# A change to a kernel

A Trainium2 kernel in raw Bass. Each change is traced through the code before it is run; then its result is given, and at the end why.

## The inputs

From the reference program:

~~~python
D_MODEL = 1024
BATCH = 1
SEQ = 512
DEPTH = 1
D_MIX = D_MODEL
RWKV_WIDTH = D_MIX // 2
RWKV_HEAD_DIM = 64
RWKV_HEADS = RWKV_WIDTH // RWKV_HEAD_DIM
DECAY_LORA = 64
ICLR_LORA = 64
GATE_LORA = 128
GLA_V_WIDTH = D_MIX - RWKV_WIDTH
GLA_HEADS = 4
GLA_DV = GLA_V_WIDTH // GLA_HEADS
GLA_DK = GLA_DV // 2
GLA_K_WIDTH = GLA_HEADS * GLA_DK
GLA_GATE_LORA = 16
GLA_TAU = 16.0
GLA_CHUNK = 16
N_GROUPS = 4
EXPERTS_PER_GROUP = 8
N_EXPERTS = N_GROUPS * EXPERTS_PER_GROUP
TOP_K = 2
D_EXPERT = 512
MOE_BLOCK = 128
RMS_EPS = 1e-6
RWKV_GN_EPS = 64e-5
RWKV_SPLITS = (RWKV_WIDTH, RWKV_WIDTH, RWKV_WIDTH, DECAY_LORA, DECAY_LORA, ICLR_LORA, ICLR_LORA, GATE_LORA)
GLA_SPLITS = (GLA_K_WIDTH, GLA_K_WIDTH, GLA_V_WIDTH, GLA_GATE_LORA, GLA_GATE_LORA, GLA_V_WIDTH)
RWKV_COLS = sum(RWKV_SPLITS)
D_IN_PROJ = RWKV_COLS + sum(GLA_SPLITS)
DEPTH_2 = 2
GRID_W = 64
CTX_LEN = 256
N_EVEN = (DEPTH_2 + 1) // 2
N_ODD = DEPTH_2 // 2
RNN_WIDTH = D_MODEL // 2
LRU_HEADS = 8
LRU_C = 8.0
def setup_inputs(seed=0):
    out = dict(first_inputs(seed))
    for name, value in second_inputs(seed + 1).items():
        if name != "x":
            out[name + "_2"] = value
    return out
def setup_inputs(seed=0):
    import zlib
    import numpy as np
    out = dict(_drawn_inputs(seed))
    spreads = {}
    factors = {'rw_a0_f': 2.746,
     'rw_a0_b': 2.721,
     'rw_ln_b': 4.363,
     'moe_b_coarse': 6.249,
     'moe_b_fine': 4.809,
     'conv_a_b_2': 3.578,
     'lru_br_2': 64.0,
     'lru_bi_2': 40.948,
     'conv_b_b_2': 8.0,
     'filt_freq_2': 2.812,
     'cf_b1_2': 8.0,
     'cf_dw_b_2': 8.0,
     'cf_ln_g_2': 2.759,
     'cf_ln_b_2': 32.71,
     'cf_b2_2': 24.053,
     'rw_w2_f': 3.108,
     'rw_w2_b': 2.674,
     'norm2_g_2': 2.678}
    for name, (base, spread) in spreads.items():
        noise = np.random.default_rng([zlib.crc32(name.encode()), seed]).standard_normal(out[name].shape)
        drawn = base * np.exp(spread * noise) if base else spread * noise
        out[name] = jnp.asarray(drawn.astype(out[name].dtype))
    for name, factor in factors.items():
        out[name] = (out[name] * factor).astype(out[name].dtype)
    return out
~~~

## The kernel

This version passes the check below. Parts that the changes do not touch are left out, as marked.

~~~python
import math
from contextlib import ExitStack
import numpy as np
import concourse.bass as bass
from concourse import mybir
ALU = mybir.AluOpType
ACT = mybir.ActivationFunctionType
F32 = mybir.dt.float32
F32R = mybir.dt.float32r
I32 = mybir.dt.int32
U32 = mybir.dt.uint32
AX = mybir.AxisListType
P = 128
D = 1024
KD = D // P
T = 512
KT = T // P
RMS_EPS = 1e-6
RW = 512
CT = RW // P
# ... lines 21 to 29 left out
RW_CHUNK, RW_LEVELS = 64, 6
# ... lines 31 to 71 left out
        self.sem, self.n = sem, 0
    def up(self, by=1):
        self.n += by
        return self.sem, by
class Since:
    def __init__(self, counter, ahead=0):
        self.counter, self.base = counter, counter.n + ahead
    def up(self, by=1):
        return self.counter.up(by)
    def at(self, n):
        return self.counter.sem, self.base + n
# ... lines 83 to 96 left out
    def put(name, v, rows=P):
# ... lines 98 to 138 left out
    tok, to = row % RW_CHUNK, np.arange(RW_CHUNK)[None, :]
# ... lines 140 to 150 left out
    cols.add("reset", np.tile(np.arange(T) % RW_CHUNK != 0, (P, 1)))
# ... lines 152 to 166 left out
def build(nc, A, out, vec_at, const_at):
    ctx = ExitStack()
    with ctx:
# ... lines 170 to 172 left out
        def sbuf(stack, name, shape, dt=F32):
            names[name] = names.get(name, 0) + 1
            if names[name] > 1:
                name = f"{name}_{names[name]}"
            return stack.enter_context(nc.sbuf_tensor("s_" + name, shape, dt))
        def place(name, at, shape, dt=F32):
            names[name] = names.get(name, 0) + 1
            return nc.alloc_sbuf_tensor_at(f"s_{name}_{names[name]}", shape, dt, offset=at)
        ps = ctx.enter_context(nc.psum_tensor("ps", [P, 8, 512], F32))
# ... lines 182 to 187 left out
        ident, ones, head_ones, before, spread = (table(n, P) for n in ("ident", "ones", "head_ones", "before", "spread"))
        slots, experts, overflows = table("slots", SLOTS), table("experts", N_EXP1), table("overflows", N_OVER)
        first4, first8 = table("first4", 4), table("first8", 8)
        def vcol(name, k, n=1):
            at = vec_at[name] + k
            return vec[:, at:at + n]
        inputs_in = signal("inputs_in")
        mm_done = signal("mm_done")
# ... lines 196 to 199 left out
        dve_out = signal("dve_out")
        act_out = signal("act_out")
# ... lines 202 to 216 left out
        def vlink(ins):
            ins.then_inc(*dve_step.up())
            nc.vector.wait_ge(dve_step.sem, dve_step.n)
# ... lines 220 to 300 left out
        class Modulation:
# ... lines 302 to 325 left out
            def vector(self, dve, first, end):
                for u in range(first, min(end, len(self.jobs))):
                    l, m, which = self.jobs[u]
# ... lines 329 to 352 left out
        def project_first(W, rows, masks, masks_in, parts, proj, gla_q, gla_k, gla_v, gla_gl, gla_og, sums, back, reset, jobs):
            w, spans = w_first, first_spans
            def flat(t):
                return t.rearrange("p c n -> p (c n)")
# ... lines 357 to 370 left out
            ends = {max(i for i, t in enumerate(tiles) if t[0] == u): u for u in range(len(spans))}
            starts = {min(i for i, t in enumerate(tiles) if t[0] == u): u for u in range(len(spans))}
            with ExitStack() as st:
# ... lines 374 to 383 left out
                spare = [flat(proj[:, 2 * t:2 * t + 2, :]) for t in range(KT)]
                warmed, gl_split, squared, ms_done, root_done = (Since(x) for x in (norm_dst, norm_sums_here, norm_squared, norm_ms, norm_root))
                diag_done, turned, x_hi, x_lo = (Since(x) for x in (norm_diag, norm_spread, norm_hi, norm_lo))
                m0, a0, v0, p0 = mm_done.n, act_evac.n, dve_out.n, pool_out.n
# ... lines 388 to 393 left out
                with nc.Block() as block:
# ... lines 395 to 406 left out
                    def _(pool):
                        nc.gpsimd.memset(pad[:], 0.0).then_inc(*pool_out.up())
# ... lines 409 to 447 left out
                    def _(act):
# ... lines 449 to 453 left out
                        for t in range(2, KT):
                            nc.scalar.activation(spare[t], rows[:, t, :], ACT.Square, accum_out=total[:, t:t + 1]).then_inc(*squared.up())
                        act.wait_ge(*ms_done.at(1))
                        nc.scalar.activation(root[:], ms[:], ACT.Sqrt).then_inc(*root_done.up())
                        W.split_hi(act, 0)
                        act.wait_ge(inputs_in.sem, 32)
                        for k in range(KD):
                            act.wait_ge(*turned.at(k + 1))
                            nc.scalar.activation(parts[0][:, k, :], ps[:, k, :], ACT.Copy, scale=vcol("ln1_w", k)).then_inc(*x_hi.up())
                        W.split_hi(act, 1)
                        act.wait_ge(small_here.sem, 48)
                        nc.scalar.activation(gl_parts[0][:], w_gl[:], ACT.Copy).then_inc(*gl_split.up())
# ... lines 466 to 471 left out
                        for i, (u, j, kind, idx) in enumerate(tiles):
                            act.wait_ge(mm_done.sem, m0 + i + 1)
                            src = ps[:, i % 8, :]
                            if kind == "rwkv":
                                if idx >= 3:
                                    act.wait_ge(dve_out.sem, v0 + idx - 2)
                                ins = nc.scalar.activation(pad[:, idx % 3, 1:T + 1], src, ACT.Copy)
                            elif kind == "qk":
                                dst = gla_q if idx < 2 else gla_k
# ... lines 481 to 497 left out
                            if i == z_end:
                                act.wait_ge(act_evac.sem, a0 + i + 1)
                                alink(nc.scalar.activation(flat(back), flat(back), ACT.Exp, scale=-1.0))
                                nc.scalar.activation(flat(back), flat(back), ACT.Ln, bias=1.0).then_inc(gates.sem, 1)
# ... lines 502 to 505 left out
                    def _(dve):
# ... lines 507 to 512 left out
                        dve.wait_ge(*squared.at(2))
# ... lines 514 to 516 left out
                        dve.wait_ge(inputs_in.sem, 32)
                        V.tensor_tensor(diag[:], bcast(ident, KT), rstd[:].unsqueeze(2).to_broadcast([P, KT, P]), ALU.mult).then_inc(*diag_done.up())
                        W.split_lo_unit(dve, 0)
                        for k in range(KD):
                            dve.wait_ge(*x_hi.at(k + 1))
                            V.scalar_tensor_tensor(parts[1][:, k, :], ps[:, k, :], vcol("ln1_w", k), parts[0][:, k, :].bitcast(F32), ALU.mult, ALU.subtract).then_inc(*x_lo.up())
# ... lines 523 to 525 left out
                        V.tensor_tensor(gl_parts[1][:], w_gl[:], gl_parts[0][:].bitcast(F32), ALU.subtract).then_inc(*gl_split.up())
                        for i, (u, j, kind, idx) in enumerate(tiles):
                            if kind == "rwkv":
                                dve.wait_ge(act_evac.sem, a0 + i + 1)
                                p, dst = pad[:, idx % 3, 1:T + 1], proj[:, idx, :]
                                vlink(nc.vector.tensor_tensor(dst, pad[:, idx % 3, 0:T], pad[:, idx % 3, 2:T + 2], ALU.add))
                                vlink(nc.vector.scalar_tensor_tensor(dst, dst, 0.5, p, ALU.mult, ALU.subtract))
                                nc.vector.scalar_tensor_tensor(dst, dst, vcol("rw_mu", idx), p, ALU.mult, ALU.add).then_inc(*dve_out.up())
# ... lines 534 to 536 left out
                                dve.wait_ge(gates.sem, 1)
                                vlink(nc.vector.tensor_tensor(flat(back), flat(back), flat(sums), ALU.add))
                            if i in (z_end + 3, z_end + 4):
                                d = i - z_end - 3
                                way = slice(None, None, -1) if d else slice(None)
                                for c in range(2):
                                    ins = nc.vector.tensor_tensor_scan(sums[:, 2 * d + c, way], reset, back[:, 2 * d + c, way], 0.0, ALU.mult, ALU.add)
                                vlink(ins)
                            if i == z_end + 5:
                                blocks = [x.rearrange("p c (b i) -> p (c b) i", i=GLA_SUB) for x in (back, sums)]
                                mid = blocks[1][:, :, GLA_SUB // 2:GLA_SUB // 2 + 1]
                                nc.vector.tensor_tensor(blocks[0], blocks[1], mid.to_broadcast([P, 4 * T // GLA_SUB, GLA_SUB]), ALU.subtract)
# ... lines 549 to 595 stand in the diff
            v0 = dve_evac.n
            jobs = [(src, dst, n) for src, dst in pairs for n in range(src.shape[2] // P)]
            with nc.Block() as block:
                @block.tensor
                def _(pe):
                    for j, (src, dst, n) in enumerate(jobs):
                        if j >= 8:
                            if j % 2:
                                pe.wait_ge(act_evac.sem, a0 + (j - 8) // 2 + 1)
                            else:
                                pe.wait_ge(dve_evac.sem, v0 + (j - 8) // 2 + 1)
                        n_c = src.shape[1]
                        for c in range(n_c):
                            last = nc.tensor.transpose(ps[:, j % 8, c * P:(c + 1) * P], src[:, c, n * P:(n + 1) * P], ident)
                        last.then_inc(*mm_done.up())
                @block.scalar
                def _(act):
                    for j, (src, dst, n) in enumerate(jobs):
                        if j % 2:
                            act.wait_ge(mm_done.sem, m0 + j + 1)
                            nc.scalar.activation(dst[:, n, :], ps[:, j % 8, 0:src.shape[1] * P], ACT.Copy).then_inc(*act_evac.up())
                @block.vector
                def _(dve):
                    for j, (src, dst, n) in enumerate(jobs):
# ... lines 620 to 709 stand in the diff
            C, N_STEP, BLK, TOP = RW_CHUNK, T // RW_CHUNK, 2 * CT, RW_LEVELS - 1
            qt, rt, kt, bt, tot, v_back = (bufs[n] for n in ("q", "r", "k", "b", "tot", "v_back"))
            X2, Z2, N2, RB2, RK2, S2, vt2, diag2 = (bufs[n] for n in ("X", "Z", "N", "RB", "RK", "S", "v_tok", "diag"))
            U, BT, rhs, sa, b_tok, k_tok = (bufs[n] for n in ("U", "BT", "rhs", "sa", "b_tok", "k_tok"))
            same, strict, incl = masks["same64"], masks["strict64"], masks["incl64"]
            first, first_t = masks["level0"], masks["level0_t"]
            rows = (slice(0, C), slice(C, 2 * C))
            blocks = [(d, c) for d in range(2) for c in range(CT)]
            def level(l):
                return masks["levels"][:, (l - 1) * (C // 2):l * (C // 2)]
            def part(ap, l, which):
                return ap.rearrange("p h (m two b) -> p h m two b", two=2, b=2 ** l)[:, :, :, which, :]
# ... lines 722 to 758 left out
            with ExitStack() as st:
                pe_did, dve_did, act_did, pool_did = (signal("rw_" + n) for n in ("pe", "dve", "act", "pool"))
                later = Modulation(st, side, at=(SCAN_AT["mod_w"], SCAN_AT["mod_silu"]))
                with nc.Block() as block:
                    @block.sync
                    def _(sp):
                        later.load(sp)
# ... lines 766 to 892 left out
                    def _(dve):
                        tt, sided = nc.vector.tensor_tensor, 0
                        dve.wait_ge(pool_did.sem, 1)
                        for i, job in enumerate(jobs):
# ... lines 897 to 900 left out
                            X, Z, N, RB, RK = (x[j % 2] for x in (X2, Z2, N2, RB2, RK2))
# ... lines 902 to 935 left out
        def rwkv_output(proj, y, kd_sum, g2, ahead):
            v_ = proj[:, 8:12, :]
            with ExitStack() as st:
                sq = sbuf(st, "gn_sq", [P, CT, T])
                m0, v0, a0 = mm_done.n, dve_out.n, act_out.n
# ... lines 941 to 943 left out
                    def _(sp):
                        ahead.load(sp, 0, 2)
                    @block.gpsimd
                    def _(pool):
                        ahead.split_lo(pool, 0, 2)
                        ahead.early = True
# ... lines 950 to 967 left out
                    def _(act):
                        ahead.split_hi(act, 0)
                        ahead.split_hi(act, 1)
                        act.wait_ge(dve_out.sem, v0 + CT + 1)
                        nc.scalar.activation(sq[:, 0, :], sq[:, 0, :], ACT.Sqrt).then_inc(*act_out.up())
# ... lines 973 to 992 left out
        def gla_mixer(q, k, v, sums, back, og, o, both):
            NT, C, N, HALF = 2, GLA_CHUNK, GLA_N, GLA_SUB
            limit = math.exp(GLA_CLAMP)
            rows = (slice(0, 64), slice(64, 128))
            def flat(t):
                return t.rearrange("p c n -> p (c n)")
            def way(t, d):
                return t[:, d * NT:(d + 1) * NT, :]
            def chunks(t, d):
                return way(t, d).rearrange("p c (n i) -> p (c n) i", i=C)
            with ExitStack() as st:
                ek, eq, kc, qc = (sbuf(st, "g_" + n, [P, 2 * NT, T]) for n in ("ek", "eq", "kc", "qc"))
                ex = sbuf(st, "g_ex", [P, 2 * NT, N * HALF])
                keys = [sbuf(st, f"g_keys{d}", [P, NT, N, 2 * C]) for d in range(2)]
                last_decay = sbuf(st, "g_last", [P, 2 * NT, N])
                kt = sbuf(st, "g_kt", [P, 2, N, NT, C])
                att = sbuf(st, "g_att", [P, 2, N, NT, C])
                S = sbuf(st, "g_S", [P, 2, N, NT, P])
                sq = sbuf(st, "g_sq", [P, 4, 512])
                on = sbuf(st, "g_on", [P, N, NT, P])
                mean, root, scale = (sbuf(st, "g_" + n, [P, N * NT]) for n in ("mean", "root", "scale"))
                to_end, exped, scaled_k, kt_ps, kt_sb, att_ps, att_sb, u_ps, state, qc_sb = (signal("gla_" + n) for n in ("to_end", "exped", "scaled", "kt_ps", "kt_sb", "att_ps", "att_sb", "u_ps", "state", "qc_sb"))
                o_ps, squared, meaned, rooted, normed, turned = (signal("gla_" + n) for n in ("o_ps", "squared", "meaned", "rooted", "normed", "turned"))
# ... lines 1016 to 1140 left out
                            dve.wait_ge(exped.sem, EXP[(d, "ex")])
# ... lines 1142 to 1195 left out
        route_weights_here = signal("route_weights_here")
        route_zeroed = signal("route_zeroed")
        route_src_hi = signal("route_src_hi")
        route_src_lo = signal("route_src_lo")
        route_shift_done = signal("route_shift_done")
        route_x_based = signal("route_x_based")
        route_x_done = signal("route_x_done")
        route_xw_done = signal("route_xw_done")
        route_sq_done = signal("route_sq_done")
        route_total_done = signal("route_total_done")
        route_bias_here = signal("route_bias_here")
        route_scored = signal("route_scored")
        route_ms_done = signal("route_ms_done")
        route_root_done = signal("route_root_done")
        route_rstd_done = signal("route_rstd_done")
        route_lg_done = signal("route_lg_done")
        route_row_done = signal("route_row_done")
        route_row_out = signal("route_row_out")
        route_row_hi = signal("route_row_hi")
# ... lines 1215 to 1438 left out
                def _(sp):
                    R.sync_weights(sp, A["moe_w_route"], A["moe_b_route"], R.row_bias[0:1, :])
                    R.sync_ring(sp, load_ahead)
                @block.gpsimd
                def _(pool):
                    R.gpsimd(pool)
# ... lines 1445 to 1457 left out
                def _(act):
                    R.scalar_tiles(act)
                    act.wait_ge(dve_out.sem, v0 + 1)
                    nc.scalar.activation(t4[:], t4[:], ACT.Exp).then_inc(*act_out.up())
                    R.scalar_rows(act, 0, 3)
                    act.wait_ge(dve_out.sem, v0 + 2)
                    nc.scalar.activation(col["e2"][:], col["e2"][:], ACT.Exp).then_inc(*act_out.up())
                    R.scalar_rows(act, 3, 2 * KT)
# ... lines 1466 to 1549 left out
                def _(sp):
                    R.sync_weights(sp, A["router_2"][l], A["router_2"][l].rearrange("(p k) e -> p k e", p=P), w_dealt[:])
                    R.sync_ring(sp, load_ahead, True)
                @block.gpsimd
                def _(pool):
                    R.gpsimd(pool)
# ... lines 1556 to 1572 left out
                def _(act):
                    R.scalar_tiles(act)
                    act.wait_ge(dve_out.sem, v0 + 1)
                    nc.scalar.activation(lg[:], lg[:], ACT.Exp).then_inc(*act_out.up())
                    R.scalar_rows(act, 0, 2 * KT)
# ... lines 1578 to 1751 left out
                    def _(pool):
                        nc.gpsimd.memset(Y_hi[:].bitcast(F32), 0.0).then_inc(zeroed.sem, 1)
                        nc.gpsimd.memset(Y_lo[:].bitcast(F32), 0.0).then_inc(zeroed.sem, 1)
                        nc.gpsimd.memset(GT[:].bitcast(F32), 0.0).then_inc(zeroed.sem, 1)
# ... lines 1756 to 1953 left out
                    def _(pool):
                        nc.gpsimd.memset(hid[:], 0.0).then_inc(mm.sem, 1)
                        pool.wait_ge(mm.sem, 1)
                        nc.gpsimd.memset(G[:], 0.0).then_inc(dve_did.sem, 1)
# ... lines 1958 to 2006 left out
                    def _(act):
                        n = blocks(act)
                        with act.If(n > 0):
                            with act.Fori(0, N_OVER) as o:
                                with act.If(o < n):
                                    act.wait_ge(mm.sem, o * NP + p_at["gate"] + 1)
                                    act.wait_ge(dve_did.sem, o * NV + 1)
                                    nc.scalar.activation(hid[0:SLOTS, :], ps[0:SLOTS, 2, :], ACT.Silu).then_inc(silu.sem, 1)
# ... lines 2015 to 2119 left out
                    def _(sp):
                        M.load(sp)
# ... lines 2122 to 2281 left out
                        def scan(j):
                            way = slice(None, None, -1) if j >= CT else slice(None)
                            return V.tensor_tensor_scan(h[:, j, way], r[:, j, way], i_[:, j, way], 0.0, ALU.mult, ALU.add)
# ... lines 2285 to 2345 left out
        def lru_and_filters(xa, gates, rate, start, total, spec, Kc, Ks, at):
# ... lines 2347 to 2372 left out
            with nc.Block() as block:
                @block.sync
                def _(sp):
                    for dst, src in ((z[:], A["hy_z"]), (w1[:], A["filt_w1_2"]), (w2[:], A["filt_w2_2"])):
                        sp.dma_start(dst, src).then_inc(*hidden_in.up(16))
                    for dst, src in ((w3[:], A["filt_w3_2"]), (win[:], A["hy_window"].rearrange("(t p) c -> p t c", p=P)),
                                     (spec[:], A["hy_spectrum"].rearrange("(t p) f -> p t f", p=P))):
                        sp.dma_start(dst, src).then_inc(*tables_in.up(16))
# ... lines 2381 to 2444 left out
                def _(dve):
# ... lines 2446 to 2472 left out
                    def scan(j):
                        dve.wait_ge(pool_out.sem, p0 + j + 1)
                        dve.wait_ge(act_out.sem, a0 + 4 * n_j + j + 1)
                        vlink(V.tensor_tensor(i_[:, j, :], i_[:, j, :], th[:, j, :], ALU.mult))
                        way = slice(None, None, -1) if j >= CT else slice(None)
                        V.tensor_tensor_scan(h[:, j, way], r[:, j, way], i_[:, j, way], start[:, j:j + 1], ALU.mult, ALU.add).then_inc(*dve_out.up())
# ... lines 2479 to 2498 left out
                def _(pool):
                    for j in range(n_j):
                        pool.wait_ge(act_out.sem, a0 + n_j + j + 1)
                        nc.gpsimd.tensor_tensor(i_[:, j, :], i_[:, j, :], xa[:, j % CT, :], ALU.mult).then_inc(*pool_out.up())
                    for c in range(CT):
                        pool.wait_ge(dve_out.sem, v0 + n_j + CT + c + 1)
                        nc.gpsimd.tensor_tensor(h[:, CT + c, :], h[:, CT + c, :], h[:, c, :], ALU.add).then_inc(*pool_out.up())
                        pool.wait_ge(pool_out.sem, p0 + n_j + c + 1)
                        nc.gpsimd.tensor_tensor(total[:, c, :], total[:, c, :], h[:, CT + c, :], ALU.mult)
        def hyena_conv(o, z, to, gates, spec, inv, inv_here, Kc, Ks, ahead, at):
            with ExitStack() as st:
# ... lines 2510 to 2518 left out
                m0, a0, v0, e0 = mm_done.n, act_evac.n, dve_out.n, dve_evac.n
# ... lines 2520 to 2522 left out
                    def _(sp):
                        if not ahead.loaded:
                            sp.dma_start(inv[:], A["hy_inverse"].rearrange("(f p) t -> p f t", p=P)).then_inc(inv_here.sem, 16)
                            ahead.load(sp, 0, 2)
                            ahead.loaded = True
# ... lines 2528 to 2639 left out
        def conformer(W, u, acc, at, shift, ahead, loaded):
# ... lines 2641 to 2649 left out
            squared, in_dst, in_hi, in_lo = (Since(norm_squared), signal("cf_squared_odd")), Since(norm_dst), Since(norm_hi), Since(norm_lo)
            gated, mixed, meaned, centred, ln_squared, ln_scaled = (signal("cf_" + n) for n in ("gated", "mixed", "meaned", "centred", "squared", "scaled"))
            m0, a0, p0 = mm_done.n, act_out.n, pool_out.n
# ... lines 2653 to 2655 left out
            with nc.Block() as block:
                @block.sync
                def _(sp):
                    W.load(sp, loaded)
                    W.all_split(sp)
                    ahead.load(sp, 0, 2)
                @block.gpsimd
                def _(pool):
                    nc.gpsimd.memset(inverse[:], 1.0 / D).then_inc(*pool_out.up())
# ... lines 2665 to 2727 left out
                def _(dve):
# ... lines 2729 to 2745 left out
                    for m in range(KD):
                        dve.wait_ge(act_out.sem, a0 + m + 1)
                        V.scalar_tensor_tensor(u[:, m, :], bank(m, 0), vcol("cf_b1_2", m), sig[:, m % 2, :], ALU.add, ALU.mult).then_inc(gated.sem, 1)
                        W.split_lo_unit(dve, m + 2)
                        dve.wait_ge(gated.sem, m + 1)
# ... lines 2751 to 2759 left out
                    for c in range(KD):
                        V.tensor_tensor(acc[:, c, :], acc[:, c, :], ps[:, MEAN, :], ALU.subtract).then_inc(centred.sem, 1)
# ... lines 2762 to 2766 left out
                    for c in range(KD):
                        V.scalar_tensor_tensor(acc[:, c, :], acc[:, c, :], vcol("cf_ln_g_2", c), L.spread, ALU.mult, ALU.mult).then_inc(ln_scaled.sem, 1)
        def norm_and_store(gain, gain_here):
            with ExitStack() as st:
# ... lines 2771 to 2776 left out
                turned, summed, meaned, rooted, scaled_rows = signal("out_turned"), signal("out_summed"), signal("out_meaned"), signal("out_rooted"), signal("out_scaled")
                s0 = stored.n
                with nc.Block() as block:
                    @block.sync
                    def _(sp):
                        for t in range(KT):
                            sp.wait_ge(scaled_rows.sem, 2 * t + 2)
                            sp.dma_start(out[t * P:(t + 1) * P, :], rows[:, t, :]).then_inc(*stored.up(16))
                        sp.wait_ge(stored.sem, s0 + 16 * KT)
                    @block.tensor
                    def _(pe):
                        for t in range(KT):
                            for half in range(2):
                                for c in range(4):
                                    last = nc.tensor.transpose(ps[:, 2 * t + half, c * P:(c + 1) * P], xT[:, half * 4 + c, t * P:(t + 1) * P], ident)
                                last.then_inc(turned.sem, 1)
                    @block.scalar
                    def _(act):
                        for t in range(KT):
                            for half in range(2):
                                act.wait_ge(turned.sem, 2 * t + half + 1)
                                nc.scalar.activation(square[:, half, :], ps[:, 2 * t + half, :], ACT.Square, accum_out=part[:, t, half:half + 1]).then_inc(summed.sem, 1)
                            act.wait_ge(meaned.sem, t + 1)
                            nc.scalar.activation(root[:, t:t + 1], ms[:, t:t + 1], ACT.Sqrt).then_inc(rooted.sem, 1)
                    @block.vector
                    def _(dve):
                        V = nc.vector
                        dve.wait_ge(gain_here.sem, 16)
                        for t in range(KT):
                            at = slice(t, t + 1)
                            dve.wait_ge(summed.sem, 2 * t + 2)
                            vlink(V.tensor_tensor(ms[:, at], part[:, t, 0:1], part[:, t, 1:2], ALU.add))
                            V.tensor_scalar(ms[:, at], ms[:, at], 1.0 / D, RMS_EPS, ALU.mult, ALU.add).then_inc(meaned.sem, 1)
                            dve.wait_ge(rooted.sem, t + 1)
# ... lines 2811 to 2820 left out
        with ExitStack() as blk1:
            mix = sbuf(blk1, "mix", [P, 2 * CT, T])
            with ExitStack() as mixers:
# ... lines 2824 to 2827 left out
                masks = {n: mk[:, const_at[n] - first_mask:const_at[n] - first_mask + size] for n, size in sizes.items()}
                proj = sbuf(mixers, "proj", [P, 15, T])
                with ExitStack() as gla:
                    gla_q = sbuf(gla, "gla_q", [P, 2, T])
                    gla_k = sbuf(gla, "gla_k", [P, 2, T])
                    gla_v = sbuf(gla, "gla_v", [P, GLA_N, 2, P])
                    gla_gl = sbuf(gla, "gla_gl", [32, T])
                    gla_og = sbuf(gla, "gla_og", [P, CT, T])
                    with ExitStack() as first:
                        rows = mix[:].rearrange("p (t h) n -> p t (h n)", h=2)
                        parts = [sbuf(first, f"h_part{j}", [P, KD, T], F32R) for j in range(2)]
                        W = first_weights(first)
                        project_first(W, rows, mk, A["consts"][:, const_at["base_end"] + 1:], parts, proj, gla_q, gla_k, gla_v, gla_gl, gla_og, mix[:, 0:CT, :], mix[:, CT:2 * CT, :], masks["reset"], [(0, m, 0) for m in range(MOD_COLS)])
                    gla_mixer(gla_q, gla_k, gla_v, mix[:, 0:CT, :], mix[:, CT:2 * CT, :], gla_og, mix[:, CT:2 * CT, :], masks["both64"])
                with ExitStack() as rwkv:
                    w2 = sbuf(rwkv, "w2s", [P, RW])
                    a2 = sbuf(rwkv, "a2s", [P, RW])
# ... lines 2845 to 2856 stand in the diff
                        for n in ("X", "Z", "N", "RB", "RK", "v_tok"):
                            bufs[n] = [old.pop(), old.pop()]
                        for n in ("S", "diag"):
                            bufs[n] = [sbuf(scan, "rw_" + n, [P, 2 * CT, RW_CHUNK]) for _ in range(2)]
                        bufs["U"] = {l: sbuf(scan, "rw_U", [P, 2 * CT, RW_CHUNK]) for l in range(1, RW_LEVELS)}
                        for n in ("BT", "rhs", "sa", "b_tok", "k_tok"):
                            bufs[n] = sbuf(scan, "rw_" + n, [P, 2 * CT, RW_CHUNK])
                        rwkv_scan(bufs, proj[:, 8:12, :], mix[:, 0:CT, :], masks, [(0, m, 1) for m in range(16)] + [(1, m, 0) for m in range(MOD_SCAN)])
                    W = square_weights(FIRST_W_AT, A["w_out"])
                    rwkv_output(proj, mix[:, 0:CT, :], kd_sum, g2, W)
            with ExitStack() as moe:
# ... lines 2868 to 2884 left out
                N = EvenInputs(NORM_AT)
# ... lines 2886 to 2890 left out
        def moe_choice(l, W, src, norm, shift, out_gate, gate, bias=None, load_also=None):
# ... lines 2892 to 2944 left out
    ins = {"vectors": vectors.array(), "consts": consts.array(), "gla_gw2": gw2, "x": a["x"][0], "w_in": a["w_in"][0]}
    for name in ("rw_w2_f", "rw_w2_b", "rw_a2_f", "rw_a2_b", "rw_g2", "w_out"):
        ins[name] = a[name][0]
# ... lines 2948 to 2951 left out
        ins[name] = a[name][0]
# ... lines 2953 to 2955 left out
        ins[name] = a[name][0]
    for name in ("w_mod_2", "router_2", "exp_w1_2", "exp_w3_2", "exp_w2_2"):
        ins[name] = a[name]
# ... lines 2959 to 2969 left out
    ins, vec_at, const_at = layout(inputs)
    nc = bacc.Bacc("TRN2", target_bir_lowering=False, num_devices=1)
    A = {name: nc.dram_tensor(f"in_{name}", v.shape, mybir.dt.from_np(v.dtype), kind="ExternalInput").ap() for name, v in ins.items()}
# ... lines 2973 to 2976 left out
~~~

## The check

Each version is built for the chip and then run in the instruction-level simulator with its race detector on. The run must end, and the outputs must be finite and agree with the reference within bounds. A version can fail by a data race, a semaphore race, a deadlock, NaN or inf, wrong values, a read of memory that it has not written, or a refusal by the build. The simulator fills memory that was never written with NaN and refuses most reads of bytes that still belong to an earlier tile.

## Change 1, to the kernel above

~~~diff
--- before.py
+++ after.py
@@ -549,47 +549,6 @@
                             M.vector(dve, until[i - 1] if i else 0, until[i])
                         M.all_done(dve)
                         finish_modulation(0)
-        def rwkv_keys(proj, kk, w2, a2, g2, lnk):
-            r_, k_, v_ = proj[:, 0:4, :], proj[:, 4:8, :], proj[:, 8:12, :]
-            with ExitStack() as st:
-                sq = sbuf(st, "sq", [P, CT, T])
-                m0, a0, v0, l0 = mm_done.n, act_out.n, dve_out.n, inputs_in.n
-                with nc.Block() as block:
-                    @block.sync
-                    def _(sp):
-                        sp.dma_start(w2[0:64, :], A["rw_w2_f"]).then_inc(*inputs_in.up(16))
-                        sp.dma_start(w2[64:128, :], A["rw_w2_b"]).then_inc(*inputs_in.up(16))
-                        sp.dma_start(a2[0:64, :], A["rw_a2_f"]).then_inc(*inputs_in.up(16))
-                        sp.dma_start(a2[64:128, :], A["rw_a2_b"]).then_inc(*inputs_in.up(16))
-                        sp.dma_start(g2[:], A["rw_g2"]).then_inc(*inputs_in.up(16))
-                        sp.wait_ge(inputs_in.sem, l0 + 80)
-                    @block.vector
-                    def _(dve):
-                        for c in range(CT):
-                            vlink(nc.vector.tensor_scalar(kk[:, c, :], k_[:, c, :], vcol("rw_k_k", c), None, ALU.mult))
-                            nc.vector.tensor_tensor(sq[:, c, :], kk[:, c, :], kk[:, c, :], ALU.mult).then_inc(*dve_out.up())
-                        dve.wait_ge(act_out.sem, a0 + 1)
-                        vlink(nc.vector.tensor_scalar(sq[:, 0, :], sq[:, 0, :], 1e-12, None, ALU.max))
-                        nc.vector.reciprocal(sq[:, 1, :], sq[:, 0, :]).then_inc(*dve_out.up())
-                        for c in range(CT):
-                            dve.wait_ge(mm_done.sem, m0 + 2 + c)
-                            nc.vector.tensor_tensor(kk[:, c, :], kk[:, c, :], ps[:, 1 + c, :], ALU.mult)
-                    @block.tensor
-                    def _(pe):
-                        for c in range(CT):
-                            pe.wait_ge(dve_out.sem, v0 + c + 1)
-                            last = nc.tensor.matmul(ps[32 * c:32 * c + 32, 0, :], head_ones[:, 0:P:4], sq[:, c, :], start=True, stop=True)
-                        last.then_inc(*mm_done.up())
-                        pe.wait_ge(dve_out.sem, v0 + CT + 1)
-                        for c in range(CT):
-                            r = slice(32 * c, 32 * c + 32)
-                            nc.tensor.matmul(ps[:, 1 + c, :], spread[r, :], sq[r, 1, :], start=True, stop=True).then_inc(*mm_done.up())
-                    @block.scalar
-                    def _(act):
-                        act.wait_ge(mm_done.sem, m0 + 1)
-                        nc.scalar.activation(sq[:, 0, :], ps[:, 0, :], ACT.Sqrt).then_inc(*act_out.up())
-                        nc.scalar.activation(proj[:, 14, :], proj[:, 14, :], ACT.Sigmoid)
-                        nc.scalar.activation(proj[:, 12, :], proj[:, 12, :], ACT.Tanh)
         def to_tokens(pairs):
             m0 = mm_done.n
             a0 = act_evac.n
@@ -620,90 +579,154 @@
                         if j % 2 == 0:
                             dve.wait_ge(mm_done.sem, m0 + j + 1)
                             nc.vector.tensor_copy(dst[:, n, :], ps[:, j % 8, 0:src.shape[1] * P]).then_inc(*dve_evac.up())
-        def rwkv_prepare(proj, kk, w2, a2, kd_sum, bufs, reset):
+        def rwkv_inputs(proj, kk, w2, a2, g2, kd_sum, bufs, spare, reset):
             r_, k_, v_ = proj[:, 0:4, :], proj[:, 4:8, :], proj[:, 8:12, :]
             qt, rt, kt, bt, tot, v_back = (bufs[n] for n in ("q", "r", "k", "b", "tot", "v_back"))
+            sq = kt[:, 1]
             decay = math.exp(-0.5)
+            w0_at, a0_at = ("rw_w0_f", "rw_w0_b"), ("rw_a0_f", "rw_a0_b")
             def flat(t):
                 return t[:, :, :].rearrange("p c n -> p (c n)")
+            squared, summed, inverted, spreaded, scaled_keys = (Since(x) for x in (route_sq_done, route_scored, route_rstd_done, route_row_done, route_xw_done))
+            tanh_done, low_done, sig_done, rooted, kd_done, exped = (Since(x) for x in (route_row_out, mm_done, route_row_hi, route_root_done, route_bias_here, act_out))
+            kept, scanned, subbed, ex_read, decayed = (Since(x) for x in (route_ms_done, route_total_done, route_src_lo, route_x_done, route_lg_done))
+            here = Since(inputs_in)
             with ExitStack() as st:
                 sg, cc, ex, a_, kd2 = (sbuf(st, "rw_" + n, [P, CT, T]) for n in ("sg", "cc", "ex", "a", "kd"))
                 keep = sbuf(st, "rw_keep", [P, CT])
-                m0, a0, v0 = mm_done.n, act_out.n, dve_out.n
-                PER_ACT, PER_DVE = 2 * CT + 6, 4
+                sgs, ccs, as_, kds = (sg, spare), (cc, v_back), (a_, qt[:, 1]), (kd_sum, kd2)
+                EX, SG, CC, TOT = 1, 2, 3, 4
                 with nc.Block() as block:
+                    @block.sync
+                    def _(sp):
+                        for to, name in ((w2[0:64, :], "rw_w2_f"), (w2[64:128, :], "rw_w2_b"), (a2[0:64, :], "rw_a2_f"), (a2[64:128, :], "rw_a2_b"), (g2[:], "rw_g2")):
+                            sp.dma_start(to, A[name]).then_inc(*here.up(16))
+                        sp.wait_ge(*here.at(80))
                     @block.tensor
                     def _(pe):
-                        for d in range(2):
+                        def head_sums(c):
+                            pe.wait_ge(*squared.at(c + 1))
+                            nc.tensor.matmul(ps[32 * c:32 * c + 32, 0, :], head_ones[:, 0:P:4], sq[:, c, :], start=True, stop=True).then_inc(*summed.up())
+                        def low_w(d, c):
                             rows = slice(64 * d, 64 * d + 64)
-                            for j in range(2 * CT):
-                                if d == 1:
-                                    pe.wait_ge(act_out.sem, a0 + j + 1)
-                                c, w, x = j % CT, (w2, a2)[j // CT], proj[rows, 12 + j // CT, :]
-                                nc.tensor.matmul(ps[:, j, :], w[rows, c * P:(c + 1) * P], x, start=True, stop=True).then_inc(*mm_done.up())
+                            nc.tensor.matmul(ps[:, 4 + c, :], w2[rows, c * P:(c + 1) * P], proj[rows, 12, :], start=True, stop=True).then_inc(*low_done.up())
+                        def low_a(d, c, bank):
+                            rows = slice(64 * d, 64 * d + 64)
+                            nc.tensor.matmul(ps[:, bank, :], a2[rows, c * P:(c + 1) * P], proj[rows, 13, :], start=True, stop=True).then_inc(*low_done.up())
+                        head_sums(0)
+                        head_sums(1)
+                        pe.wait_ge(*here.at(64))
+                        pe.wait_ge(*tanh_done.at(1))
+                        low_w(0, 0)
+                        low_w(0, 1)
+                        head_sums(2)
+                        head_sums(3)
+                        low_w(0, 2)
+                        low_w(0, 3)
+                        for c in range(CT):
+                            pe.wait_ge(*sig_done.at(c + 1))
+                            low_a(0, c, 4 + c)
+                        pe.wait_ge(*inverted.at(1))
+                        for c in range(CT):
+                            r = slice(32 * c, 32 * c + 32)
+                            nc.tensor.matmul(ps[:, c, :], spread[r, :], sq[r, 1, :], start=True, stop=True).then_inc(*spreaded.up())
+                        for c in range(CT):
+                            pe.wait_ge(*sig_done.at(CT + c + 1))
+                            low_w(1, c)
+                        for c in range(CT):
+                            pe.wait_ge(*scaled_keys.at(c + 1))
+                            low_a(1, c, c)
                     @block.scalar
                     def _(act):
-                        for d in range(2):
-                            w0, ka0 = ("rw_w0_b", "rw_a0_b") if d else ("rw_w0_f", "rw_a0_f")
-                            kd = kd2 if d else kd_sum
-                            if d == 1:
-                                act.wait_ge(dve_out.sem, v0 + PER_DVE)
-                            for j in range(2 * CT):
-                                c, name, dst = j % CT, (w0, ka0)[j // CT], (sg, a_)[j // CT]
-                                act.wait_ge(mm_done.sem, m0 + d * 2 * CT + j + 1)
-                                nc.scalar.activation(dst[:, c, :], ps[:, j, :], ACT.Sigmoid, bias=vcol(name, c)).then_inc(*act_out.up())
-                            act.wait_ge(act_out.sem, a0 + d * PER_ACT + 2 * CT)
-                            act.wait_ge(dve_out.sem, v0 + d * PER_DVE + 1)
+                        def sigmoids(d, which):
                             for c in range(CT):
-                                ins = nc.scalar.activation(kd[:, c, :], a_[:, c, :], ACT.Identity, bias=keep[:, c:c + 1], scale=vcol("rw_k_a", c))
-                            ins.then_inc(*act_out.up())
-                            act.wait_ge(dve_out.sem, v0 + d * PER_DVE + 2)
-                            nc.scalar.activation(flat(ex), flat(cc), ACT.Exp, scale=decay).then_inc(*act_out.up())
-                            act.wait_ge(dve_out.sem, v0 + d * PER_DVE + 3)
-                            nc.scalar.activation(flat(sg), flat(sg), ACT.Exp, scale=-decay).then_inc(*act_out.up())
-                            act.wait_ge(act_out.sem, act_out.n)
-                            nc.scalar.activation(flat(cc), flat(cc), ACT.Exp, scale=-decay).then_inc(*act_out.up())
-                            act.wait_ge(act_out.sem, act_out.n)
-                            ends = cc[:, :, 0:T:RW_CHUNK] if d else cc[:, :, RW_CHUNK - 1:T:RW_CHUNK]
+                                n = (2 * d + which) * CT + c
+                                bank = c if d and which else 4 + c
+                                act.wait_ge(*low_done.at(n + 1))
+                                nc.scalar.activation((sgs, as_)[which][d][:, c, :], ps[:, bank, :], ACT.Sigmoid, bias=vcol((w0_at, a0_at)[which][d], c)).then_inc(*sig_done.up())
+                        def gains(d):
+                            act.wait_ge(*kept.at(1))
+                            act.wait_ge(*sig_done.at((2 * d + 2) * CT))
+                            for c in range(CT):
+                                ins = nc.scalar.activation(kds[d][:, c, :], as_[d][:, c, :], ACT.Identity, bias=keep[:, c:c + 1], scale=vcol("rw_k_a", c))
+                            ins.then_inc(*kd_done.up())
+                        def decays(d):
+                            act.wait_ge(*scanned.at(d + 1))
+                            if d:
+                                act.wait_ge(*ex_read.at(1))
+                            nc.scalar.activation(flat(ex), flat(ccs[d]), ACT.Exp, scale=decay).then_inc(*exped.up())
+                            act.wait_ge(*subbed.at(d + 1))
+                            nc.scalar.activation(flat(sgs[d]), flat(sgs[d]), ACT.Exp, scale=-decay).then_inc(*exped.up())
+                            act.wait_ge(*exped.at(4 * d + EX))
+                            nc.scalar.activation(flat(ccs[d]), flat(ccs[d]), ACT.Exp, scale=-decay).then_inc(*exped.up())
+                            act.wait_ge(*exped.at(4 * d + CC))
+                            ends = ccs[d][:, :, 0:T:RW_CHUNK] if d else ccs[d][:, :, RW_CHUNK - 1:T:RW_CHUNK]
                             to = tot[:, :, d * CT:(d + 1) * CT].rearrange("p n c -> p c n")
-                            nc.scalar.activation(to[:, :, ::-1] if d else to, ends, ACT.Copy).then_inc(*act_out.up())
-                            if d == 0:
-                                nc.scalar.activation(v_back[:, :, ::-1], v_[:, :, :], ACT.Copy).then_inc(*act_out.up())
+                            nc.scalar.activation(to[:, :, ::-1] if d else to, ends, ACT.Copy).then_inc(*exped.up())
+                        nc.scalar.activation(proj[:, 12, :], proj[:, 12, :], ACT.Tanh).then_inc(*tanh_done.up())
+                        sigmoids(0, 0)
+                        act.wait_ge(*summed.at(CT))
+                        nc.scalar.activation(sq[:, 0, :], ps[:, 0, :], ACT.Sqrt).then_inc(*rooted.up())
+                        sigmoids(0, 1)
+                        nc.scalar.activation(proj[:, 14, :], proj[:, 14, :], ACT.Sigmoid)
+                        gains(0)
+                        sigmoids(1, 0)
+                        sigmoids(1, 1)
+                        decays(0)
+                        gains(1)
+                        decays(1)
+                        act.wait_ge(*exped.at(4 + TOT))
+                        act.wait_ge(*decayed.at(2))
+                        nc.scalar.activation(v_back[:, :, ::-1], v_[:, :, :], ACT.Copy)
                     @block.vector
                     def _(dve):
                         V = nc.vector
-                        for d in range(2):
-                            kd = kd2 if d else kd_sum
-                            ad, vd = a0 + d * PER_ACT, v0 + d * PER_DVE
-                            def way(ap):
-                                return ap[:, :, ::-1] if d else ap
-                            q, r, k, b = (way(x[:, d]) for x in (qt, rt, kt, bt))
-                            if d == 0:
-                                V.tensor_scalar(keep[:], vcol("rw_k_a", 0, CT), -1.0, 1.0, ALU.mult, ALU.add).then_inc(*dve_out.up())
-                            else:
-                                V.tensor_copy(keep[:], keep[:]).then_inc(*dve_out.up())
+                        def scan(d):
                             for c in range(CT):
-                                dve.wait_ge(act_out.sem, ad + c + 1)
-                                x, s = (cc[:, c, ::-1], sg[:, c, ::-1]) if d else (cc[:, c, :], sg[:, c, :])
+                                dve.wait_ge(*sig_done.at(2 * d * CT + c + 1))
+                                x, s = (ccs[1][:, c, ::-1], sgs[1][:, c, ::-1]) if d else (cc[:, c, :], sg[:, c, :])
                                 ins = V.tensor_tensor_scan(x, reset, s, 0.0, ALU.mult, ALU.add)
-                            ins.then_inc(*dve_out.up())
-                            dve.wait_ge(dve_out.sem, vd + 2)
-                            V.tensor_tensor(flat(sg), flat(cc), flat(sg), ALU.subtract).then_inc(*dve_out.up())
-                            dve.wait_ge(act_out.sem, ad + 2 * CT + 1)
-                            vlink(V.tensor_tensor(flat(kd), flat(kd), flat(k_), ALU.mult))
-                            V.tensor_tensor(flat(a_), flat(a_), flat(kk), ALU.mult)
-                            dve.wait_ge(act_out.sem, ad + 2 * CT + 2)
-                            vlink(V.tensor_tensor(k, kd[:, :, :], ex[:, :, :], ALU.mult))
-                            V.scalar_tensor_tensor(b, a_[:, :, :], -1.0, ex[:, :, :], ALU.mult, ALU.mult)
-                            dve.wait_ge(act_out.sem, ad + 2 * CT + 3)
-                            V.tensor_tensor(q, kk[:, :, :], sg[:, :, :], ALU.mult)
-                            dve.wait_ge(act_out.sem, ad + 2 * CT + 4)
-                            ins = V.tensor_tensor(r, r_[:, :, :], cc[:, :, :], ALU.mult)
-                            if d == 1:
-                                vlink(ins)
-                                ins = V.tensor_tensor(flat(kd_sum), flat(kd_sum), flat(kd2), ALU.add)
-                            ins.then_inc(*dve_out.up())
-                        dve.wait_ge(dve_out.sem, v0 + 2 * PER_DVE)
+                            ins.then_inc(*scanned.up())
+                        def less_own(d):
+                            dve.wait_ge(*scanned.at(d + 1))
+                            V.tensor_tensor(flat(sgs[d]), flat(ccs[d]), flat(sgs[d]), ALU.subtract).then_inc(*subbed.up())
+                        def keys(d):
+                            dve.wait_ge(*kd_done.at(d + 1))
+                            vlink(V.tensor_tensor(flat(kds[d]), flat(kds[d]), flat(k_), ALU.mult))
+                        def gated(d):
+                            V.tensor_tensor(flat(as_[d]), flat(as_[d]), flat(kk), ALU.mult)
+                        def products(d):
+                            q, r, k, b = ((x[:, d, :, ::-1] if d else x[:, d]) for x in (qt, rt, kt, bt))
+                            dve.wait_ge(*exped.at(4 * d + EX))
+                            vlink(V.tensor_tensor(k, kds[d][:, :, :], ex[:, :, :], ALU.mult))
+                            V.scalar_tensor_tensor(b, as_[d][:, :, :], -1.0, ex[:, :, :], ALU.mult, ALU.mult).then_inc(*ex_read.up())
+                            dve.wait_ge(*exped.at(4 * d + SG))
+                            dve.wait_ge(*ex_read.at(d + 1))
+                            V.tensor_tensor(q, kk[:, :, :], sgs[d][:, :, :], ALU.mult)
+                            dve.wait_ge(*exped.at(4 * d + TOT))
+                            V.tensor_tensor(r, r_[:, :, :], ccs[d][:, :, :], ALU.mult).then_inc(*decayed.up())
+                        for c in range(CT):
+                            vlink(V.tensor_scalar(kk[:, c, :], k_[:, c, :], vcol("rw_k_k", c), None, ALU.mult))
+                            V.tensor_tensor(sq[:, c, :], kk[:, c, :], kk[:, c, :], ALU.mult).then_inc(*squared.up())
+                        V.tensor_scalar(keep[:], vcol("rw_k_a", 0, CT), -1.0, 1.0, ALU.mult, ALU.add).then_inc(*kept.up())
+                        scan(0)
+                        less_own(0)
+                        dve.wait_ge(*rooted.at(1))
+                        vlink(V.tensor_scalar(sq[:, 0, :], sq[:, 0, :], 1e-12, None, ALU.max))
+                        V.reciprocal(sq[:, 1, :], sq[:, 0, :]).then_inc(*inverted.up())
+                        for c in range(CT):
+                            dve.wait_ge(*spreaded.at(c + 1))
+                            V.tensor_tensor(kk[:, c, :], kk[:, c, :], ps[:, c, :], ALU.mult).then_inc(*scaled_keys.up())
+                        keys(0)
+                        scan(1)
+                        dve.wait_ge(*scaled_keys.at(CT))
+                        gated(0)
+                        products(0)
+                        less_own(1)
+                        keys(1)
+                        gated(1)
+                        products(1)
+                        vlink(V.tensor_tensor(flat(kd_sum), flat(kd_sum), flat(kd2), ALU.add))
                         for c in range(CT):
                             V.scalar_tensor_tensor(kd_sum[:, c, :], r_[:, c, :], vcol("rw_r_k", c), kd_sum[:, c, :], ALU.mult, ALU.mult)
         def rwkv_scan(bufs, v_, y, masks, side):
@@ -2845,12 +2868,11 @@
                     g2 = sbuf(rwkv, "g2s", [P, RW])
                     kk = sbuf(rwkv, "rw_kk", [P, CT, T])
                     kd_sum = sbuf(rwkv, "rw_kd_sum", [P, CT, T])
-                    rwkv_keys(proj, kk, w2, a2, g2, None)
                     with ExitStack() as scan:
                         bufs = {n: sbuf(scan, "rw_" + n, [P, 2, CT, T]) for n in ("q", "r", "k", "b")}
                         bufs["v_back"] = sbuf(scan, "rw_v_back", [P, CT, T])
                         bufs["tot"] = sbuf(scan, "rw_tot", [P, T // RW_CHUNK, 2 * CT])
-                        rwkv_prepare(proj, kk, w2, a2, kd_sum, bufs, masks["reset"])
+                        rwkv_inputs(proj, kk, w2, a2, g2, kd_sum, bufs, mix[:, 0:CT, :], masks["reset"])
                         def again(t, n):
                             return [t.rearrange("p c n -> p (c n)")[:, m * T:(m + 1) * T].rearrange("p (h i) -> p h i", i=RW_CHUNK) for m in range(n)]
                         old = again(proj[:, 0:8, :], 8) + again(kk[:, :, :], 4)
~~~

### Trace

1. Inventory, in diff order.
- Hunk 1 deletes `rwkv_keys`: its own `sq` buffer, five loads on `inputs_in`, a wait for 80 on SP, the head-norm matmuls in banks 0 to 4, and the Tanh/Sigmoid of `proj` rows 12 and 14.
- Hunk 2 turns `rwkv_prepare` into `rwkv_inputs`. `sq` is now `kt[:, 1]`, direction 1 uses `spare`, `v_back` and `qt[:, 1]`, and the two passes interleave. Handshakes are `Since` views of the `route_*` signals, `mm_done`, `act_out` and `inputs_in`. Banks are 0–3 and 4–7.
- Hunk 3 drops the first call and passes `mix[:, 0:CT, :]` as `spare`.

2. Space. `sq` is gone; `sg, cc, ex, a_, kd2, keep` have the same shapes as before, and `spare` and the other direction-1 buffers are aliases. Nothing grows.

3. PE counting on `low_done`. The order is `low_w(0,0..3)` = 1..4, `low_a(0,0..3)` = 5..8, `low_w(1,..)` = 9..12, `low_a(1,..)` = 13..16. ACT waits for `n + 1` with `n = (2 * d + which) * CT + c`: 1 for (0,0,0), 5 for (0,1,0), 9 for (1,0,0), 16 for (1,1,3). They agree. The bank read is `4 + c` except `c` for the last group, as PE writes it.

4. Do PSUM banks collide? `low_a(0, c, 4 + c)` follows `sig_done.at(c + 1)`, the sigmoid that drained that bank. `low_w(1, c)` follows `sig_done.at(CT + c + 1)`. Bank 0 holds head sums in quadrants 0..3; ACT reads it after `summed.at(CT)`. The spread matmuls overwrite banks 0–3 after `inverted`, which follows `rooted`, which follows that ACT read. `low_a(1, c, c)` follows `scaled_keys.at(c + 1)`, the DVE read of bank `c`. All closed.

5. Does anything cycle? PE stops at `inverted`; that needs DVE `scan(0)` (sig 1..4) and `rooted`, both reachable from `low_w(0,*)` and the four head sums. ACT `sigmoids(0, 1)` needs `low_a(0,*)`, which PE issues before `inverted`. `gains(0)` needs `kept` and sig 8. `sigmoids(1, 1)` needs `scaled_keys`, which DVE reaches without waiting on ACT beyond `rooted`. DVE `keys(0)` needs `kd_done.at(1)`, and `scan(1)` needs sig 9..12. `decays(1)` needs `ex_read.at(1)` from `products(0)`, whose `exped` values 1, 2, 4 come from `decays(0)`. No cycle.

6. `sq = kt[:, 1]`. Who still uses it when `products(1)` writes `k` there? The last readers are the spread matmuls; DVE waited for `spreaded` 1..4 earlier. ACT's Sqrt into `sq[:, 0]` follows all head-sum reads by `summed.at(CT)`. The reciprocal into `sq[:, 1]` follows `rooted`, hence also those reads. Closed.

7. `as_[1] = qt[:, 1]`. `q` for d = 1 overwrites it; `b` read it before, and `dve.wait_ge(*ex_read.at(d + 1))` stands between. Writing `as_` in place in `gated(d)` comes after `kd_done`, so ACT has read it. The read in `b` follows a `vlink` on the later `k` product, so `gated`'s result has landed on that FIFO engine. Closed.

8. `ex`, `ccs`, `sgs`. Reuse of `ex` waits for `ex_read.at(1)`, and the `k` read before it was vlinked. The in-place Exp of `sgs` and `ccs` follows `subbed.at(d + 1)`; `ccs` additionally follows `exped.at(4 * d + EX)`. The final `v_back` copy waits `exped` 8 and `decayed` 2, the last reads of `ccs[1]`. `spare` is the `sums` half of `mix`; the GLA output goes to the other half, `mix[:, CT:2 * CT, :]`. Closed.

9. Borrowed counters. Each is raised by one engine here: `squared`, `inverted`, `kept` and the like by DVE, `summed` and `spreaded` by PE, `sig_done`, `rooted`, `kd_done` and `tanh_done` by ACT. How the router later rebases them is left out. `Since` takes `counter.n` at construction, so this block's own targets are right.

10. The loads. SP issues five DMAs without a wait between them, in the order w2 front, w2 back, a2 front, a2 back, g2, each `.then_inc(*here.up(16))`. The total is 80. PE executes `pe.wait_ge(*here.at(64))`, then `low_w(0, 0)` reads `w2[0:64]`; later matmuls read the other halves of `w2` and `a2`. Only SP waits for 80, and no other PE wait mentions `here`.

11. Does 64 mean the first four loads have landed? All five increments go to one semaphore and are in flight together. The count 64 can be made of loads 1–4, or of g2 plus any three of the others, or of partial counts from all five. The Trainium skill's DMA page says completion is not FIFO per issuing engine and that an intermediate value does not tell which bytes have landed; it reports stale reads when two in-flight DMAs share a semaphore. On HWDGE the sequencer even posts 16 − k at once for a DMA using k < 16 engines. `w2[0:64]` has 64 rows, so k there may be 16, but the per-engine +1s of g2 still mix in.

12. Does some other line order it? `pe.wait_ge(*tanh_done.at(1))` concerns ACT only. `squared` concerns DVE. The SP wait for 80 is at the end of the SP stream and PE is not behind it until the block ends. The removed version waited for the full 80 in an earlier block before any matmul read these weights; that protection went with the deletion. So the wait at 64 can be met by different sets of increments, and the `w2` and `a2` reads behind it are not ordered after their writes.

13. Other visible partial waits? `inputs_in.sem, 32` and `small_here.sem, 48` in `project_first` are waits whose producers are left out. The final store waits for its whole sum. None settles the 64-of-80 case.

14. Weighing. The banks, counts, aliases and wait chains close. One fault stands: `here.at(64)` while 80 is outstanding on one semaphore, present on every schedule since no increment of g2 is held back. It would be met at the first `low_w`, as an ambiguous wait, with an unordered weight read as its consequence. The remaining doubt is whether the detector treats loads from one issuing queue as ordered. The forecast is a semaphore race.

Verdict before the run: it fails with a semaphore race (chance of passing: 24 in 100).

### Result

The version failed with a semaphore race.

~~~text
SemaphoreRace: PE (I-2205) waits for semaphore $100 inputs_in >= 96, which can be met by SP (I-2192) (incremented it to 48), SP (I-2193) (incremented it to 64), SP (I-2194) (incremented it to 80), SP (I-2195) (incremented it to 96) and also by SP (I-2193) (incremented it to 64), SP (I-2194) (incremented it to 80), SP (I-2195) (incremented it to 96), SP (I-2196) (incremented it to 112): on hardware the wait may pass after either.
~~~

## Trying a fix

Steps 10 to 12 found this: with a base of 32, `here.at(64)` is PE's wait (I-2205) for 96, and SP's I-2192 to I-2196 lift `inputs_in` to 112. Only `here.at(80)`, the full total, leaves no choice of loads.

~~~diff
--- before.py
+++ after.py
@@ -616,5 +616,5 @@
                         head_sums(0)
                         head_sums(1)
-                        pe.wait_ge(*here.at(64))
+                        pe.wait_ge(*here.at(80))
                         pe.wait_ge(*tanh_done.at(1))
                         low_w(0, 0)
~~~

At 112 all five loads must have landed, so one set alone meets the wait, and every read of `w2` and `a2` follows it on PE. SP issues the loads without waiting for compute, so no cycle arises, and no count or space changes. The remaining risk is a second fault behind the first, most likely in the left-out router lines that reuse the borrowed `route_*` counters; the printed chains close. Chance of passing: 88 in 100.

The patched version passed the check.

The run confirms that the full total closes the race and that no second fault shows in this check; the patched version was not run on a chip. It adds more order than needed: PE now also waits for `g2`, which its matmuls here never read. "Only `here.at(80)`" holds while all five loads share `inputs_in` and SP issues `g2` without first waiting for the other four; with `g2` counted on a semaphore of its own, 64 would be exact.

## Why change 1 failed

The deciding rule is on the Trainium skill's DMA page: DMA completion is not FIFO per issuing engine, so with several loads in flight on one semaphore, a count below their total does not tell which have landed. Before the change, `sp.wait_ge(inputs_in.sem, l0 + 80)` in an earlier block covered all five.

A run on a chip could read stale bytes in place of the weights: that page reports stale reads observed on trn2 from such sharing.

The trace in hindsight. The forecast was right. Steps 10 to 12 decided it, and they hold. The result settles the doubt in step 14: in judging this wait on their shared semaphore, the checker does not treat loads issued by one engine as completing in order. The message reports the wait itself, not a stale read; that the `w2` and `a2` reads in step 12 are unordered follows from the printed code, since, as step 11 says, the count 64 can be made of partial counts from all five loads. The patched version's pass agrees with the steps that close the banks, counts and aliases. Step 9 on later rebasing of the counters and step 13 on producers of other partial waits rest on left-out lines, as they say.

To carry over. Where a wait counts only some of the loads that raise a semaphore, see that each load left out is ordered after the wait, or after the loads that it counts have landed; otherwise the wait does not tell which loads have landed.
